# A change to a kernel

A Trainium2 kernel in Tile for eight cores. Each change is traced through the code before it is run; then its result is given, and at the end why.

## The inputs

From the reference program:

~~~python
D_MODEL = 2048
BATCH = 1
SEQ = 256
DEPTH = 1
N_META = 16
N_HEADS = 8
N_KV_HEADS = 2
HEAD_DIM = 128
ATTN_WIDTH = N_HEADS * HEAD_DIM
KV_WIDTH = N_KV_HEADS * HEAD_DIM
N_IDX_HEADS = 16
IDX_DIM = 64
TOPK_MAX = 256
CONV_WIDTH = D_MODEL // 2
CONV_K = 3
D_FF = 5632
ROPE_THETA = 500000.0
ROT_DIV = 4
Q_BLOCK = 128
EPS = 1e-6
kernel_name = "hybrid_dsa_shortconv_macaron_block"
SPLITS = [ATTN_WIDTH, KV_WIDTH, KV_WIDTH, N_IDX_HEADS * IDX_DIM, IDX_DIM, N_IDX_HEADS,
          CONV_WIDTH, CONV_WIDTH, CONV_WIDTH, D_MODEL, D_MODEL]
IN_COLS = int(sum(SPLITS))
SPLIT_POINTS = [int(v) for v in np.cumsum(SPLITS)[:-1]]
_drawn_inputs = setup_float32
def setup_float32(seed: int = 0) -> dict:
    key = jax.random.key(0)
    ks = jax.random.split(key, 20)
    f32 = jnp.float32
    def w(k, shape, fan_in):
        return jax.random.normal(k, shape, f32) * (fan_in ** -0.5)
    def gain(k, shape):
        return 1.0 + 0.02 * jax.random.normal(k, shape, f32)
    L = DEPTH
    return {
        "x": jax.random.normal(ks[0], (BATCH, SEQ, D_MODEL), f32),
        "meta_tokens": jax.random.normal(ks[1], (N_META, D_MODEL), f32),
        "ffn1_norm_g": gain(ks[2], (L, D_MODEL)),
        "ffn1_w_gate": w(ks[3], (L, D_MODEL, D_FF), D_MODEL),
        "ffn1_w_up": w(ks[4], (L, D_MODEL, D_FF), D_MODEL),
        "ffn1_w_down": w(ks[5], (L, D_FF, D_MODEL), D_FF),
        "mix_norm_g": gain(ks[6], (L, D_MODEL)),
        "w_in": w(ks[7], (L, D_MODEL, IN_COLS), D_MODEL),
        "q_norm_g": gain(ks[8], (L, HEAD_DIM)),
        "k_norm_g": gain(ks[9], (L, HEAD_DIM)),
        "conv_w": w(ks[10], (L, CONV_K, CONV_WIDTH), CONV_K),
        "conv_b": 0.01 * jax.random.normal(ks[11], (L, CONV_WIDTH), f32),
        "w_attn_branch": w(ks[12], (L, ATTN_WIDTH, D_MODEL), ATTN_WIDTH),
        "w_conv_branch": w(ks[13], (L, CONV_WIDTH, D_MODEL), CONV_WIDTH),
        "w_out": w(ks[14], (L, D_MODEL, D_MODEL), D_MODEL),
        "ffn2_norm_g": gain(ks[15], (L, D_MODEL)),
        "ffn2_w_gate": w(ks[16], (L, D_MODEL, D_FF), D_MODEL),
        "ffn2_w_up": w(ks[17], (L, D_MODEL, D_FF), D_MODEL),
        "ffn2_w_down": w(ks[18], (L, D_FF, D_MODEL), D_FF),
    }
def setup_float32(seed=0):
    import zlib
    import numpy as np
    out = dict(_drawn_inputs(seed))
    spreads = {}
    factors = {'ffn1_norm_g': 4.243,
     'q_norm_g': 84.061,
     'k_norm_g': 27.85,
     'conv_b': 48.138,
     'ffn2_norm_g': 7.819}
    for name, (base, spread) in spreads.items():
        noise = np.random.default_rng([zlib.crc32(name.encode()), seed]).standard_normal(out[name].shape)
        drawn = base * np.exp(spread * noise) if base else spread * noise
        out[name] = __import__('jax').numpy.asarray(drawn.astype(out[name].dtype))
    for name, factor in factors.items():
        out[name] = (out[name] * factor).astype(out[name].dtype)
    return out
def setup_inputs():
    return {k: jnp.asarray(v).astype(jnp.bfloat16) for k, v in setup_float32(0).items()}
~~~

## The kernel

This version passes the check below. Parts that the changes do not touch are left out, as marked.

~~~python
import ml_dtypes
import numpy as np
import concourse.bass as bass
import concourse.tile as tile
from concourse import mybir
BF = mybir.dt.bfloat16
FH = mybir.dt.float16
F32 = mybir.dt.float32
ACT = mybir.ActivationFunctionType
ALU = mybir.AluOpType
AX = mybir.AxisListType
ALLC = ("core_a", "core_b", "hbm")
T = 272
NM = 16
NT = 256
# ... lines 16 to 22 stand in the diff
        "ffn1_w_up": (None, None, ALLC),
        "ffn1_w_down": (None, ALLC, None),
        "ffn2_w_gate": (None, None, ALLC),
        "ffn2_w_up": (None, None, ALLC),
# ... lines 27 to 31 left out
        "w_attn_branch": (None, None, ALLC),
        "w_conv_branch": (None, None, ALLC),
        "w_out": (None, None, ALLC),
# ... lines 35 to 51 left out
def _tables():
# ... lines 53 to 55 left out
    sel = (p[:, None] % 32 == p[None, :] % 32).astype(np.float32)
# ... lines 57 to 61 left out
    for c in range(8):
# ... lines 63 to 70 left out
        percore.append(np.concatenate([cos, sin, rot, cm], axis=1))
        pcf.append(np.tile(np.array([[kk, 1.0 - kk, EPS * kk + (1.0 - kk), 0.0]], np.float32), (128, 1)))
    bf = np.float16
    return common.astype(bf), np.concatenate(percore, 0).astype(bf), np.concatenate(pcf, 0)
def kernel(tc: tile.TileContext, ins: dict, outs: list) -> None:
# ... lines 76 to 83 left out
    SYNC = mybir.DependencyInfo(mybir.DependencyClass.Sync, mybir.DependencyReason.DATA)
    x = ins["x"][0, :, :]
    out = outs[0][0, :, :]
    w_in = ins["w_in"][0, :, :]
    pid_sp = nc.sync.partition_id()
    pid_dve = nc.vector.partition_id()
    with (
# ... lines 91 to 110 stand in the diff
        xm = sb([16, 2048], BF, "xm", "big1")
        xa = sb([128, 2048], BF, "xa", "s4a")
        xb = sb([128, 2048], BF, "xb", "s4b")
        identb = sb([128, 128], BF, "identb")
        vr1 = sb([16, 128], BF, "vr1")
        vr = sb([10, 128], BF, "vr")
# ... lines 117 to 119 left out
        xs_m = sb([16, 256], BF, "xs_m")
        xs = sb([128, 2, 256], BF, "xs")
        g = nc.gpsimd
        nc.scalar.dma_start(out=identb[:], in_=ident_d[:, :])
        nc.scalar.dma_start(out=vr1[:], in_=ins["ffn1_norm_g"][0, :].rearrange("(k p) -> k p", p=128))
        for i in range(2):
            c = slice(i * 1024, (i + 1) * 1024)
# ... lines 127 to 130 left out
        ident = com[:, 0:128]
        sel = com[:, 128:256]
        rotA, rotI = com[:, 256:384], com[:, 384:512]
        cosA, sinA = com[:, 512:768], com[:, 768:1024]
        cosI, sinI = com[:, 1024:1280], com[:, 1280:1536]
        maskI = com[:, 1536:1540]
        cosK, sinK, rotK, cmask = pct[:, 0:272], pct[:, 272:544], pct[:, 544:672], pct[:, 672:944]
# ... lines 138 to 149 left out
        def gu_weights(f, atag):
            wg, wu = ins[f + "_w_gate"][0, :, :], ins[f + "_w_up"][0, :, :]
            wA, wB = [], []
            for i in range(4):
# ... lines 154 to 156 left out
                wA.append(t)
            if f == "ffn1":
                small_loads()
            for i in range(4):
                t = wp.tile([128, 4, 2, 448], BF, name=f"{f}B{i}", tag=f"wB{i}")
                for s, w in enumerate((wg, wu)):
                    for kk in range(2):
                        r0 = i * 512 + kk * 256
                        wdma(t[:, 2 * kk : 2 * kk + 2, s, :], w[r0 : r0 + 256, 256:704].rearrange("(k p) c -> p k c", p=128))
                wB.append(t)
            wC = ap_.tile([128, 16, 2, 64], BF, name=f"{f}C", tag="kv_all")
# ... lines 168 to 171 left out
        wd1 = []
        for j in range(6):
            n = 128 if j < 5 else 64
            t = wp.tile([n, 2048], BF, name=f"wd1_{j}", tag=f"wd{j}")
# ... lines 176 to 192 stand in the diff
        kva = (1 - hi4) * (1024 + 128 * pid_sp) + hi4 * 2560
        kvb0 = kva + (1 - hi4) * 64
        kva = nc.s_assert_within(kva, 1024, 2560)
# ... lines 196 to 220 stand in the diff
        nc.vector.memset(onesc[:], 1.0 / 2048)
        ones8 = sb([8, 128], FH, "ones8")
        nc.vector.memset(ones8[:], 1.0)
        ones128 = sb([128, 128], FH, "ones128")
# ... lines 225 to 239 stand in the diff
                nc.tensor.transpose(pt[:, o : o + 16], xm[:, k * 128 : (k + 1) * 128], identb[0:16, 0:16])
                nc.tensor.transpose(pt[:, o + 16 : o + 144], xa[:, k * 128 : (k + 1) * 128], identb)
                nc.tensor.transpose(pt[:, o + 144 : o + 272], xb[:, k * 128 : (k + 1) * 128], identb)
            for i in range(2):
                k = k0 + i
                if i:
                    nc.scalar.activation(xT[:, k, :], pt[:, i * T : (i + 1) * T], ACT.Copy, scale=g1T[:, k : k + 1])
                else:
                    nc.vector.tensor_scalar(xT[:, k, :], pt[:, i * T : (i + 1) * T], g1T[:, k : k + 1], None, ALU.mult)
        def groupA(k0):
            for k in range(k0, k0 + 2):
                for s in range(2):
                    for jj in range(2):
                        mm(pA[2 * jj + s][:, 0:T], w1A[k // 4][:, k % 4, s, jj * 128 : (jj + 1) * 128], xT[:, k, :], start=k == 0, stop=k == 15)
        x_tiles(0)
        x_tiles(2)
        for k0 in range(4, 16, 2):
            x_tiles(k0)
            groupA(k0 - 4)
# ... lines 259 to 261 left out
        nc.vector.memset(ssq[:], 1.0)
        for i, (t, n) in enumerate(((xm, 16), (xa, 128), (xb, 128))):
            junk = sb([128, 2048], BF, f"junk{i}", "big0")
            nc.scalar.activation(junk[:n, :], t[:n, :], ACT.Square, accum_out=ssq[:n, i : i + 1])
# ... lines 266 to 272 stand in the diff
            mm(r1p[:, c0 : c0 + n], ones_f[:n, :], dg[:n, :n], start=True, stop=True)
        r1 = sb([128, T], F32, "r1")
        nc.vector.tensor_copy(r1[:], r1p[:, 0:T])
        def swiglu(pg, pu, rg, ru, o, n, N):
            g1 = tmp([128, T], F32, "g1")
            u1 = tmp([128, T], F32, "u1")
            s1 = tmp([128, T], F32, "s1")
            nc.vector.tensor_tensor(g1[:n, :N], pg, rg, ALU.mult)
            nc.scalar.activation(s1[:n, :N], g1[:n, :N], ACT.Silu)
            nc.vector.tensor_tensor(u1[:n, :N], pu, ru, ALU.mult)
            nc.vector.tensor_tensor(o, s1[:n, :N], u1[:n, :N], ALU.mult)
# ... lines 284 to 318 stand in the diff
        g.tensor_scalar(onesK[:], ones128[:], pcf[:, 0:1], None, ALU.mult)
        rotAg = sb([128, 128], FH, "rotAg")
        g.tensor_scalar(rotAg[:], rotA, vT[:, 20:21], None, ALU.mult)
        rotKg = sb([128, 128], FH, "rotKg")
        g.tensor_scalar(rotKg[:], rotK, gke[:], None, ALU.mult)
        cosAg = sb([128, NT], FH, "cosAg")
        g.tensor_scalar(cosAg[:], cosA, vT[:, 20:21], None, ALU.mult)
        cosKg = sb([128, T], FH, "cosKg")
        g.tensor_scalar(cosKg[:], cosK, gke[:], None, ALU.mult)
        rs_srcs = sb([128, 2, 8, T], FH, "rs_src", "xT")
        rs_src = [rs_srcs[:, j] for j in range(2)]
        rsr = [sb([128, 8, T], FH, f"rsr{j}", f"big{j}") for j in range(2)]
        h1all = [sb([128, 8, T], FH, f"h1all{j}") for j in range(2)]
        ss_all = sb([8, 2, T], BF, "ss_all")
        qi_in = sb([128, 8, 32], FH, "qi_in")
        q_in = sb([128, 8, 32], FH, "q_in")
        kv_all = sb([128, 8, T], FH, "kv_all")
        conv_all = sb([128, 8, NT], FH, "conv_all", "s4a")
        o_all = sb([128, 8, NT], FH, "o_all", "s4b")
# ... lines 338 to 345 stand in the diff
                r = sems.pop()
# ... lines 347 to 480 stand in the diff
                maskI.unsqueeze(1).unsqueeze(3).to_broadcast([128, 2, 4, 2]), ALU.mult,
            )
            wsel = sb([128, 2, 2], F32, "wsel")
# ... lines 484 to 512 stand in the diff
                    nc.scalar.activation(rl[:], dp[:, 0:T], ACT.Relu)
                else:
                    nc.vector.tensor_scalar(rl[:], dp[:, 0:T], 0.0, None, ALU.max)
                rls.append(rl)
            for i in range(4):
                mm(iscp[:, 0:T], selw[:, i, :], rls[i][:], start=i == 0, stop=i == 3)
            work = sb([128, T], F32, "work")
            nc.vector.scalar_tensor_tensor(work[:], cmask, BIG, iscp[:, 0:T], ALU.mult, ALU.add)
            for it in range(8):
                m8 = tmp([128, 8], F32, "m8")
                nc.vector.max(out=m8[:], in_=work[:])
# ... lines 524 to 531 stand in the diff
                nc.scalar.copy(zc[:, 0:NT], zt[nm])
                zm = tmp([128, T], F32, "zm")
                g.tensor_tensor(zm[:, 0:NT], zc[:, 0:NT], r2x, ALU.mult)
                th = sb([128, NT], FH, f"th_{nm}")
                nc.scalar.activation(th[:], zm[:, 0:NT], ACT.Tanh, scale=0.5)
# ... lines 537 to 548 stand in the diff
                    nc.tensor.transpose(vp[0:n, kt * 128 : (kt + 1) * 128], kv_all[:, 2 + gg, kt * 128 : kt * 128 + n], ident)
                nc.scalar.copy(v_[:, 0:2, :], vp[:, 0:256].rearrange("p (a b) -> p a b", a=2))
                nc.scalar.copy(v_[0:16, 2, :], vp[0:16, 256:384])
# ... lines 552 to 558 stand in the diff
                nc.scalar.copy(tv[:, 0:NT], yp[:, 0:NT])
                t1_ = tmp([128, T], F32, "tv1", "zm")
                g.tensor_scalar(t1_[:, 0:NT], gates[f"gv{m}"][:], 1.0, None, ALU.add)
                g.tensor_tensor(yc[:, m, :], t1_[:, 0:NT], tv[:, 0:NT], ALU.mult)
            o_s = sb([128, 8, 32], FH, "o_s")
            scale = float(128 ** -0.5)
            for gg in range(2):
                sm = tmp([128, T], F32, "sm")
                nc.vector.scalar_tensor_tensor(sm[:], mb[:], BIG, sps[gg][:, 0:T], ALU.mult, ALU.add)
# ... lines 568 to 570 left out
                nc.vector.tensor_scalar(nb[:], mx[:], -scale, None, ALU.mult)
                P = tmp([128, T], FH, "P")
                sme = tmp([128, 1], F32, "sme")
                nc.scalar.activation(P[:], sm[:], ACT.Exp, bias=nb[:], scale=scale, accum_out=sme[:])
                rs_ = tmp([128, 1], F32, "rs_")
# ... lines 576 to 596 stand in the diff
                nc.vector.scalar_tensor_tensor(t1_[:, 0:NT], gates[f"ga{m}"][:], 1.0, yp[:, 0:NT], ALU.add, ALU.mult)
                mg = tmp([128, NT], FH, "mg", "sq")
                nc.vector.tensor_tensor(mg[:], t1_[:, 0:NT], yc[:, m, :], ALU.add)
                send(mg_all[m][:], mg[:], repeat=AG)
        w2A, w2B, w2C = gu_weights("ffn2", "wi")
        wd2 = []
        for j in range(6):
            n = 128 if j < 5 else 64
            t = wp.tile([n, 8, 256], BF, name=f"wd2_{j}", tag=f"wd{j}")
            for h in range(2):
                wdma(t[:, 4 * h : 4 * h + 4, :], ins["ffn2_w_down"][0, :, :].rearrange("(r f) c -> f r c", r=8)[j * 128 : j * 128 + n, 4 * h : 4 * h + 4, :])
            wd2.append(t)
        h2all = [sb([128, 8, NT], FH, f"h2all{j}", f"big{j}") for j in range(2)]
        ss_all2 = sb([8, 2, T], BF, "ss_all2")
        hid2 = [wp.tile([128 if j < 5 else 64, 8, NT], FH, name=f"hid2_{j}", tag=f"wA{j}" if j < 4 else f"wi{j}") for j in range(6)]
        ot_alls = sb([128, 2, 8, NT], BF, "ot_all", "xT")
        ot_all = [ot_alls[:, t] for t in range(2)]
        so2 = [t[:] for t in (*h2all, ss_all2, *hid2)] + ot_all
        with tc.collective(replica_groups=groups, shared_outs=so2, sems=11) as cc:
            sems = list(cc.sems)
            def send(dst, src, repeat=None, rearrange=None):
# ... lines 618 to 627 stand in the diff
                        mm(wps_[m][:, 0:NT], wo[R // 4][:, (2 * R + j) % 8, m * 128 : (m + 1) * 128], mg_all[j][:, R, :], start=j == 0 and R == 0, stop=j == 1 and R == 7)
            for m in range(2):
                nc.vector.scalar_tensor_tensor(h2f[:, m, :], wps_[m][:, 0:NT], 0.5, h1f[:, m, 16:T], ALU.mult, ALU.add)
                hg = tmp([128, NT], FH, "hg")
                nc.scalar.activation(hg[:], h2f[:, m, :], ACT.Copy, scale=vT[:, 18 + m : 19 + m])
                send(h2all[m][:], hg[:], repeat=AG)
                sq = tmp([128, NT], BF, "sq")
                nc.scalar.activation(sq[:], h2f[:, m, :], ACT.Square)
                mm(ssp2[0:1, 0:NT], onesc[:], sq[:], start=m == 0, stop=m == 1)
                g.tensor_copy(h2b[:, m, :], h2f[:, m, :])
            ss = tmp([1, 2, T], BF, "ss")
# ... lines 639 to 645 stand in the diff
                    k = 2 * R + piece
                    rhs = h2all[piece][:, R, :]
                    st = piece == 0 and R == 0
                    en = piece == 1 and R == 7
# ... lines 650 to 653 left out
                    else:
                        mm(bank[:, 0:NT], w2C[:, k, :, :], rhs, start=st, stop=en)
                        continue
                    mm(bank[:, 0:NT], wt[:, 0, :], rhs, start=st, stop=en, skip_group_check=True)
# ... lines 658 to 664 stand in the diff
            nc.scalar.activation(r3[:], mps[:, 0:NT], ACT.Sqrt, bias=epsc[:])
            nc.vector.reciprocal(r3[:], r3[:])
            for jt in range(6):
                gu2(jt, 1)
                b = banks[jt]
                n = 128 if jt < 5 else 64
                hs = tmp([128, NT], FH, "hs", "hg")
                if jt < 5:
                    swiglu(b[:, 0:NT], b[:, NT : 2 * NT], r3[:], r3[:], hs[:], 128, NT)
                else:
                    swiglu(b[0:64, 0:NT], b[64:128, 0:NT], r3[0:64, :], r3[64:128, :], hs[0:64, :], 64, NT)
                send(hid2[jt][:], hs[0:n, :], repeat=AG)
# ... lines 677 to 683 stand in the diff
                for jt in range(6):
                    n = 128 if jt < 5 else 64
                    for R in range(8):
                        mm(po[:, 0:NT], hid2[jt][0:n, R, ts_], wd2[jt][0:n, R, :], start=False, stop=jt == 5 and R == 7, skip_group_check=True)
                os_ = tmp([128, NT], BF, "os_", "hg")
                nc.scalar.activation(os_[:], po[:, 0:NT], ACT.Copy, scale=0.5)
                send(ot_all[tt], os_[:], repeat=AG)
                nc.sync.dma_start(out=out[ts_, :].rearrange("p (r c) -> p r c", r=8), in_=ot_all[tt])
~~~

## The check

Each version is built for the chip and then run in the instruction-level simulator with its race detector on. The run must end, and the outputs must be finite and agree with the reference within bounds. A version can fail by a data race, a semaphore race, a deadlock, NaN or inf, wrong values, a read of memory that it has not written, or a refusal by the build. The simulator fills memory that was never written with NaN and refuses most reads of bytes that still belong to an earlier tile. Tile gives a tile its slot at its first write; tiles of one tag take their slots in the order in which the code first writes them, while other ready work may be reordered; a deadlock over slots is found when the kernel is built.

## Change 1, to the kernel above

~~~diff
--- before.py
+++ after.py
@@ -16,7 +16,6 @@
 EPS = 1e-6
 BIG = -1e30
 REP = -3e38
-INFLIGHT = 3
 def input_shard_spec():
     return {
         "ffn1_w_gate": (None, None, ALLC),
@@ -91,20 +90,23 @@
         tc.tile_pool(name="wts", bufs=1) as wp,
         tc.tile_pool(name="act", bufs=1) as ap_,
         tc.tile_pool(name="tmp", bufs=2) as tp,
-        tc.psum_pool(name="psum", bufs=8) as pp,
+        tc.psum_pool(name="psum", bufs=1) as pp,
     ):
         def sb(shape, dt, name, tag=None):
             return ap_.tile(shape, dt, name=name, tag=tag or name)
         def tmp(shape, dt, name, tag=None, bufs=None):
             kw = {} if bufs is None else {"bufs": bufs}
             return tp.tile(shape, dt, name=name, tag=tag or name, **kw)
-        def ps(name, dt=F32):
-            return pp.tile([128, 512 if dt == F32 else 1024], dt, name=name, tag="ps")
+        def ps(name, dt=F32, bank=0):
+            return pp.tile([128, 512 if dt == F32 else 1024], dt, name=name, tag=f"b{bank}")
         hist = []
-        def wdma(o, i):
+        window = [6]
+        def wdma(o, i, after=None):
             d = nc.sync.dma_start(out=o, in_=i)
-            if len(hist) >= INFLIGHT:
-                tc.add_manual_dep(d.ins, hist[-INFLIGHT].ins.name, SYNC, reason="weight stream window")
+            if len(hist) >= window[0]:
+                tc.add_manual_dep(d.ins, hist[-window[0]].ins.name, SYNC, reason="weight stream window")
+            if after is not None:
+                tc.add_manual_dep(d.ins, after.ins.name, SYNC, reason="weight stream gate")
             hist.append(d)
             return d
         mm = nc.tensor.matmul
@@ -176,17 +178,16 @@
             for c in range(0, 2048, 1024):
                 wdma(t[:, c : c + 1024], ins["ffn1_w_down"][0, j * 128 : j * 128 + n, c : c + 1024])
             wd1.append(t)
-        def win_tile(name, lo, width, tag):
+        def win_tile(name, lo, width, tag, after=None):
             n = 16 * 128 // width
             ts = []
             for i in range(0, 16, n):
                 t = wp.tile([128, n, width], BF, name=f"{name}{i}", tag=tag[len(ts)])
                 for h in range(0, n, n // 2):
                     r0 = (i + h) * 128
-                    wdma(t[:, h : h + n // 2, :], w_in[r0 : r0 + n * 64, bass.ds(lo, width)].rearrange("(k p) c -> p k c", p=128))
+                    wdma(t[:, h : h + n // 2, :], w_in[r0 : r0 + n * 64, bass.ds(lo, width)].rearrange("(k p) c -> p k c", p=128), after)
                 ts.append(t)
             return lambda k, c0: ts[k // n][:, k % n, c0 : c0 + 128]
-        w_qi = win_tile("w_qi", 1536 + pid_sp * 128, 128, ["wi0"])
         w_kvt = wp.tile([128, 16, 128], BF, name="w_kv", tag="wi1")
         w_kv = lambda k, c0: w_kvt[:, k, :]
         hi4 = pid_sp >> 2
@@ -196,25 +197,11 @@
         kvb = nc.s_assert_within(kvb0, 1024, 2560)
         for s, lo in enumerate((kva, kvb)):
             wdma(w_kvt[:, :, s * 64 : (s + 1) * 64], w_in[:, bass.ds(lo, 64)].rearrange("(k p) c -> p k c", p=128))
+        w_qi = win_tile("w_qi", 1536 + pid_sp * 128, 128, ["wi0"])
         w_wi = wp.tile([128, 16, 16], BF, name="w_wi")
         wdma(w_wi[:], w_in[:, 2624:2640].rearrange("(k p) c -> p k c", p=128))
         w_q = win_tile("w_q", pid_sp * 128, 128, ["wi2"])
         w_xc = win_tile("w_xc", 2640 + pid_sp * 128, 128, ["wi3"])
-        w_gc = win_tile("w_gc", 4688 + pid_sp * 128, 128, ["wi4"])
-        w_gb = win_tile("w_gb", 3664 + pid_sp * 128, 128, ["wi5"])
-        w_ga = win_tile("w_ga", 5712 + pid_sp * 256, 256, ["wA0", "wA1"])
-        w_gv = win_tile("w_gv", 7760 + pid_sp * 256, 256, ["wA2", "wA3"])
-        wcb = wp.tile([128, 8, 256], BF, name="wcb", tag="wd0")
-        for h in range(2):
-            wdma(wcb[:, 4 * h : 4 * h + 4, :], ins["w_conv_branch"][0, h * 512 : h * 512 + 512, :].rearrange("(k p) c -> p k c", p=128))
-        wab = wp.tile([128, 8, 256], BF, name="wab", tag="wd1")
-        for h in range(2):
-            wdma(wab[:, 4 * h : 4 * h + 4, :], ins["w_attn_branch"][0, h * 512 : h * 512 + 512, :].rearrange("(k p) c -> p k c", p=128))
-        wo = [wp.tile([128, 8, 256], BF, name=f"wo{i}", tag=f"wd{2 + i}") for i in range(2)]
-        for i in range(2):
-            for h in range(2):
-                r0 = i * 1024 + h * 512
-                wdma(wo[i][:, 4 * h : 4 * h + 4, :], ins["w_out"][0, r0 : r0 + 512, :].rearrange("(k p) c -> p k c", p=128))
         ones_f = sb([128, 128], F32, "ones_f")
         nc.vector.memset(ones_f[:], 1.0)
         onesc = sb([128, 1], BF, "onesc")
@@ -225,15 +212,15 @@
         nc.vector.memset(ones128[:], 1.0 / 128)
         epsc = sb([128, 1], F32, "epsc")
         nc.vector.memset(epsc[:], EPS)
-        gps = ps("gps", BF)
+        gps = ps("gps", BF, bank=7)
         nc.tensor.transpose(gps[:, 0:16], vr1[:, :], identb[0:16, 0:16])
         g1T = sb([128, 16], F32, "g1T")
         nc.vector.tensor_copy(g1T[:], gps[:, 0:16])
         xT = sb([128, 16, T], FH, "xT")
         hid = sb([128, 6, T], FH, "hid")
-        pA = [ps(f"f1a{i}") for i in range(4)]
+        pA = [ps(f"f1a{i}", bank=i) for i in range(4)]
         def x_tiles(k0):
-            pt = ps(f"xt{k0}", BF)
+            pt = ps(f"xt{k0}", BF, bank=4 + k0 // 2 % 4)
             for i in range(2):
                 k = k0 + i
                 o = i * T
@@ -266,7 +253,7 @@
         rt = sb([128, 3], F32, "rt")
         nc.scalar.activation(rt[:], ssq[:], ACT.Sqrt, bias=epsc[:], scale=1.0 / 2048)
         nc.vector.reciprocal(rt[:], rt[:])
-        r1p = ps("r1p")
+        r1p = ps("r1p", bank=4)
         for i, (n, c0) in enumerate(((16, 0), (128, 16), (128, 144))):
             dg = tmp([128, 128], F32, "dgx", "dgp")
             nc.vector.tensor_scalar(dg[:n, :n], identb[:n, :n], rt[:n, i : i + 1], None, ALU.mult)
@@ -284,35 +271,26 @@
         for jj in range(2):
             swiglu(pA[2 * jj][:, 0:T], pA[2 * jj + 1][:, 0:T], r1[:], r1[:], hid[:, jj, :], 128, T)
         for jj in range(2):
-            pg, pu = ps(f"f1g{jj}"), ps(f"f1u{jj}")
+            pg, pu = ps(f"f1g{jj}", bank=(5, 7)[jj]), ps(f"f1u{jj}", bank=(6, 0)[jj])
             for s, p_ in enumerate((pg, pu)):
                 for k in range(16):
                     mm(p_[:, 0:T], w1B[k // 4][:, k % 4, s, jj * 128 : (jj + 1) * 128], xT[:, k, :], start=k == 0, stop=k == 15)
             swiglu(pg[:, 0:T], pu[:, 0:T], r1[:], r1[:], hid[:, 2 + jj, :], 128, T)
-        ph = ps("f1h")
+        ph = ps("f1h", bank=1)
         for k in range(16):
             mm(ph[:, 0:T], w1B[k // 4][:, k % 4, 0, 256:384], xT[:, k, :], start=k == 0, stop=k == 15)
-        pu4 = ps("f1u4")
+        pu4 = ps("f1u4", bank=2)
         for k in range(16):
             mm(pu4[:, 0:T], w1B[k // 4][:, k % 4, 1, 256:384], xT[:, k, :], start=k == 0, stop=k == 15)
         swiglu(ph[:, 0:T], pu4[:, 0:T], r1[:], r1[:], hid[:, 4, :], 128, T)
-        p5 = ps("f1h5")
+        p5 = ps("f1h5", bank=3)
         for k in range(16):
             mm(p5[:, 0:T], w1C[:, k, :, :], xT[:, k, :], start=k == 0, stop=k == 15)
         swiglu(p5[0:64, 0:T], p5[64:128, 0:T], r1[0:64, :], r1[64:128, :], hid[0:64, 5, :], 64, T)
-        vps = ps("vps", BF)
+        vps = ps("vps", BF, bank=4)
         nc.tensor.transpose(vps[:, 0:10], vr[:, :], identb[0:10, 0:10])
         vT = sb([128, 26], F32, "vT")
         nc.vector.tensor_copy(vT[:, 16:26], vps[:, 0:10])
-        xsT = sb([128, 2, T], F32, "xsT")
-        xsp = ps("xsp", BF)
-        for m in range(2):
-            o = m * T
-            c = slice(m * 128, (m + 1) * 128)
-            nc.tensor.transpose(xsp[:, o : o + 16], xs_m[:, c], identb[0:16, 0:16])
-            nc.tensor.transpose(xsp[:, o + 16 : o + 144], xs[:, 0, c], identb)
-            nc.tensor.transpose(xsp[:, o + 144 : o + 272], xs[:, 1, c], identb)
-        nc.scalar.copy(xsT[:].rearrange("p a t -> p (a t)"), xsp[:, 0 : 2 * T])
         gke = sb([128, 1], F32, "gke")
         g.tensor_scalar(gke[:], vT[:, 21:22], pcf[:, 0:1], pcf[:, 1:2], ALU.mult, ALU.add)
         onesK = sb([128, 128], FH, "onesK")
@@ -338,8 +316,6 @@
         mg_all = [sb([128, 8, NT], FH, f"mg_all{j}") for j in range(2)]
         h1f = sb([128, 2, T], F32, "h1f")
         so = [rsr[0][:], rsr[1][:], h1all[0][:], h1all[1][:], ss_all[:], qi_in[:], q_in[:], kv_all[:], conv_all[:], o_all[:], mg_all[0][:], mg_all[1][:]]
-        def finish_norm(cc, sems, N, hf, g_off, h_all, ss_dst, sspos, col0, name):
-            pass
         with tc.collective(replica_groups=groups, shared_outs=so, sems=12) as cc:
             sems = list(cc.sems)
             def send(dst, src, repeat=None, rearrange=None):
@@ -347,134 +323,167 @@
                 inc = cc.remote_dma_broadcast_einops(dst, src, remote_sem=r, repeat=repeat, rearrange=rearrange)
                 cc.wait_inc(r, inc, acquire=[dst])
             AG, A2A = "R p f -> S p R f", "R p S f -> S p R f"
-            ssp = None
-            for j in range(2):
-                for S in range(8):
-                    m = 2 * S + j
-                    pd = ps(f"pd{m}")
-                    for kt in range(6):
-                        n = 128 if kt < 5 else 64
-                        mm(pd[:, 0:T], wd1[kt][:, m * 128 : (m + 1) * 128], hid[0:n, kt, :], start=kt == 0, stop=kt == 5)
-                    if S % 2:
-                        nc.scalar.activation(rs_src[j][:, S, :], pd[:, 0:T], ACT.Copy, scale=0.5)
-                    else:
-                        nc.vector.tensor_scalar(rs_src[j][:, S, :], pd[:, 0:T], 0.5, None, ALU.mult)
-                send(rsr[j][:], rs_src[j], rearrange=A2A)
-            ssp = ps("ssp")
-            for j in range(2):
-                a4 = sb([128, 4, T], F32, f"a4_{j}", "a4")
-                nc.vector.tensor_tensor(a4[:], rsr[j][:, 0:4, :], rsr[j][:, 4:8, :], ALU.add)
-                nc.vector.tensor_tensor(a4[:, 0:2, :], a4[:, 0:2, :], a4[:, 2:4, :], ALU.add)
-                nc.vector.tensor_tensor(a4[:, 0, :], a4[:, 0, :], a4[:, 1, :], ALU.add)
-                nc.vector.tensor_tensor(h1f[:, j, :], a4[:, 0, :], xsT[:, j, :], ALU.add)
+            def down(j, S):
+                m = 2 * S + j
+                pd = ps(f"pd{m}", bank=(8 * j + S) % 5)
+                for kt in range(6):
+                    n = 128 if kt < 5 else 64
+                    mm(pd[:, 0:T], wd1[kt][:, m * 128 : (m + 1) * 128], hid[0:n, kt, :], start=kt == 0, stop=kt == 5)
+                if S % 2 or j:
+                    nc.scalar.activation(rs_src[j][:, S, :], pd[:, 0:T], ACT.Copy, scale=0.5)
+                else:
+                    nc.vector.tensor_scalar(rs_src[j][:, S, :], pd[:, 0:T], 0.5, None, ALU.mult)
+            ssp = ps("ssp", bank=5)
+            sqs, red_first = [], []
+            def reduce_h1(j):
+                red = ps(f"red{j}", bank=6 + j)
+                c = slice(j * 128, (j + 1) * 128)
+                mm(red[:, 0:16], xs_m[:, c], identb[0:16, 0:16], start=True, stop=False, skip_group_check=True)
+                for a in range(2):
+                    mm(red[:, 16 + 128 * a : 144 + 128 * a], xs[:, a, c], identb[:], start=False, stop=False, skip_group_check=True)
+                for r in range(8):
+                    f = mm(red[:, 0:T], ident, rsr[j][:, r, :], start=False, stop=r == 7, skip_group_check=True)
+                    if r == 0:
+                        red_first.append(f)
                 hg = tmp([128, T], FH, "hg")
-                nc.scalar.activation(hg[:], h1f[:, j, :], ACT.Copy, scale=vT[:, 16 + j : 17 + j])
+                nc.scalar.activation(hg[:], red[:, 0:T], ACT.Copy, scale=vT[:, 16 + j : 17 + j])
                 send(h1all[j][:], hg[:], repeat=AG)
                 sq = tmp([128, T], BF, "sq")
-                nc.scalar.activation(sq[:], h1f[:, j, :], ACT.Square)
-                mm(ssp[0:1, 0:T], onesc[:], sq[:], start=j == 0, stop=j == 1)
+                nc.scalar.activation(sq[:], red[:, 0:T], ACT.Square)
+                nc.vector.tensor_copy(h1f[:, j, :], red[:, 0:T])
+                sqs.append(sq)
+            for S in range(8):
+                down(0, S)
+            send(rsr[0][:], rs_src[0], rearrange=A2A)
+            for S in range(5):
+                down(1, S)
+            reduce_h1(0)
+            for S in range(5, 8):
+                down(1, S)
+            send(rsr[1][:], rs_src[1], rearrange=A2A)
+            zt = {}
+            plan = {}
+            def zbank(bank, *items):
+                first = True
+                for name, N, t0, w, c0 in items:
+                    o = 0 if first else 256
+                    plan[name] = (bank, o, N, t0, w, c0, first)
+                    zt[name] = bank[:, o : o + N]
+                    first = False
+            def project(name, js):
+                bank, o, N, t0, w, c0, first = plan[name]
+                for j in js:
+                    for R in range(8):
+                        f = mm(
+                            bank[:, o : o + N], w(2 * R + j, c0), h1all[j][:, R, t0 : t0 + N],
+                            start=first and j == 0 and R == 0, stop=j == 1 and R == 7, skip_group_check=True,
+                        )
+                return f
+            zbank(ps("z_kv", bank=1), ("kv", T, 0, w_kv, 0))
+            zbank(ps("z_qiq", bank=0), ("qi", NT, 16, w_qi, 0), ("q", NT, 16, w_q, 0))
+            zbank(ps("z_xc", bank=2), ("xc", 258, 14, w_xc, 0))
+            for nm in ("kv", "qi", "q", "xc"):
+                project(nm, (0,))
+            reduce_h1(1)
+            for j in range(2):
+                mm(ssp[0:1, 0:T], onesc[:], sqs[j][:], start=j == 0, stop=j == 1)
             ss = tmp([1, 2, T], BF, "ss")
             nc.vector.tensor_copy(ss[:, 0, :], ssp[0:1, 0:T])
             nc.vector.tensor_tensor(ss[:, 1, :], ssp[0:1, 0:T], ss[:, 0, :], ALU.subtract)
             send(ss_all[:], ss[:], repeat="R p a f -> S (R p) a f")
-            zt = {}
-            bank_a, bank_kv = ps("z_qiq"), ps("z_kv")
-            bank_xc, bank_gc = ps("z_xc"), ps("z_gc")
-            bank_b, bank_c, bank_d = ps("z_gbga"), ps("z_gagv"), ps("z_gv")
-            plan = [
-                ("qi", bank_a, 0, NT, 16, w_qi, 0, True),
-                ("kv", bank_kv, 0, T, 0, w_kv, 0, True),
-                ("q", bank_a, 256, NT, 16, w_q, 0, False),
-                ("xc", bank_xc, 0, 258, 14, w_xc, 0, True),
-                ("gc", bank_gc, 0, 258, 14, w_gc, 0, True),
-                ("gb", bank_b, 0, NT, 16, w_gb, 0, True),
-                ("ga0", bank_b, 256, NT, 16, w_ga, 0, False),
-                ("ga1", bank_c, 0, NT, 16, w_ga, 128, True),
-                ("gv0", bank_c, 256, NT, 16, w_gv, 0, False),
-                ("gv1", bank_d, 0, NT, 16, w_gv, 128, True),
-            ]
-            for name, bank, o, N, t0, w, c0, first in plan:
-                zt[name] = bank[:, o : o + N]
-            def project(name, j):
-                for nm, bank, o, N, t0, w, c0, first in plan:
-                    if nm != name:
-                        continue
-                    for R in range(8):
-                        mm(
-                            bank[:, o : o + N], w(2 * R + j, c0), h1all[j][:, R, t0 : t0 + N],
-                            start=first and j == 0 and R == 0, stop=j == 1 and R == 7, skip_group_check=True,
-                        )
-            for p_ in plan:
-                project(p_[0], 0)
-            mps = ps("mps")
+            after = red_first[0]
+            w_gc = win_tile("w_gc", 4688 + pid_sp * 128, 128, ["wi4"], after)
+            zbank(ps("z_gc", bank=3), ("gc", 258, 14, w_gc, 0))
+            h1owns = sb([128, 2, 8, 4, 32], FH, "h1own", "a4")
+            h1own = [h1owns[:, j] for j in range(2)]
+            def own_rows(j):
+                src = h1all[j][:, :, bass.ds(pid_dve * 32 + 16, 32)]
+                for rep in range(4):
+                    nc.vector.tensor_copy(h1own[j][:, :, rep, :], src)
+            own_rows(0)
+            project("gc", (0,))
+            kv1 = project("kv", (1,))
+            after = kv1
+            window[0] = 3
+            w_gb = win_tile("w_gb", 3664 + pid_sp * 128, 128, ["wi5"], after)
+            w_ga = win_tile("w_ga", 5712 + pid_sp * 256, 256, ["wA0", "wA1"])
+            w_gv = win_tile("w_gv", 7760 + pid_sp * 256, 256, ["wA2", "wA3"])
+            wcb = wp.tile([128, 8, 256], BF, name="wcb", tag="wd0")
+            for h in range(2):
+                wdma(wcb[:, 4 * h : 4 * h + 4, :], ins["w_conv_branch"][0, h * 512 : h * 512 + 512, :].rearrange("(k p) c -> p k c", p=128))
+            wab = wp.tile([128, 8, 256], BF, name="wab", tag="wd1")
+            for h in range(2):
+                wdma(wab[:, 4 * h : 4 * h + 4, :], ins["w_attn_branch"][0, h * 512 : h * 512 + 512, :].rearrange("(k p) c -> p k c", p=128))
+            wo = [wp.tile([128, 8, 256], BF, name=f"wo{i}", tag=f"wd{2 + i}") for i in range(2)]
+            for i in range(2):
+                for h in range(2):
+                    r0 = i * 1024 + h * 512
+                    wdma(wo[i][:, 4 * h : 4 * h + 4, :], ins["w_out"][0, r0 : r0 + 512, :].rearrange("(k p) c -> p k c", p=128))
+            zbank(ps("z_gbga", bank=4), ("gb", NT, 16, w_gb, 0), ("ga0", NT, 16, w_ga, 0))
+            project("qi", (1,))
+            mps = ps("mps", bank=5)
             for a in range(2):
                 mm(mps[:, 0:T], ones8[:], ss_all[:, a, :], start=a == 0, stop=a == 1)
             r2 = sb([128, T], F32, "r2")
             nc.scalar.activation(r2[:], mps[:, 0:T], ACT.Sqrt, bias=epsc[:])
             nc.vector.reciprocal(r2[:], r2[:])
             r2x = r2[:, 16:T]
-            h1owns = sb([128, 2, 8, 4, 32], FH, "h1own", "a4")
-            h1own = [h1owns[:, j] for j in range(2)]
-            for j in range(2):
-                src = h1all[j][:, :, bass.ds(pid_dve * 32 + 16, 32)]
-                for rep in range(4):
-                    nc.vector.tensor_copy(h1own[j][:, :, rep, :], src)
-            project("qi", 1)
-            project("kv", 1)
-            project("q", 1)
-            wps = ps("wps")
-            for j in range(2):
-                for R in range(8):
-                    mm(wps[:, 0:16], h1own[j][:, R, :, :], w_wi[:, 2 * R + j, :], start=j == 0 and R == 0, stop=j == 1 and R == 7)
+            project("q", (1,))
+            Zk = sb([128, T], FH, "Zk")
+            nc.vector.tensor_tensor(Zk[:], zt["kv"], r2[:], ALU.mult)
             Zi = sb([128, NT], FH, "Zi")
             nc.vector.tensor_tensor(Zi[:], zt["qi"], r2x, ALU.mult)
-            Zk = sb([128, T], FH, "Zk")
-            nc.vector.tensor_tensor(Zk[:], zt["kv"], r2[:], ALU.mult)
             Zq = sb([128, NT], FH, "Zq")
             nc.vector.tensor_tensor(Zq[:], zt["q"], r2x, ALU.mult)
             sqk = sb([128, T], BF, "sqk")
             nc.scalar.activation(sqk[:], Zk[:], ACT.Square)
             sqq = sb([128, NT], BF, "sqq")
             nc.scalar.activation(sqq[:], Zq[:], ACT.Square)
-            project("xc", 1)
-            rp = ps("rp_i")
+            t1k = tmp([128, T], F32, "rt1", "g1")
+            g.tensor_tensor(t1k[:], Zk[:], cosKg[:], ALU.mult)
+            t1i = tmp([128, T], F32, "rt1", "g1")
+            g.tensor_tensor(t1i[:, :NT], Zi[:], cosI, ALU.mult)
+            project("xc", (1,))
+            rp2 = ps("rp_k", bank=6)
+            mm(rp2[:, 0:T], rotKg[:], Zk[:], start=True, stop=True)
+            rp = ps("rp_i", bank=7)
             mm(rp[:, 0:NT], rotI, Zi[:], start=True, stop=True)
-            t1 = tmp([128, T], F32, "rt1", "g1")
-            t2 = tmp([128, T], F32, "rt2", "u1")
-            nc.gpsimd.tensor_tensor(t1[:, :NT], Zi[:], cosI, ALU.mult)
-            nc.vector.tensor_tensor(t2[:, :NT], rp[:, 0:NT], sinI, ALU.mult)
-            qi_s = sb([128, 8, 32], FH, "qi_s")
-            nc.vector.tensor_tensor(qi_s[:].rearrange("p a b -> p (a b)"), t1[:, :NT], t2[:, :NT], ALU.add)
-            send(qi_in[:], qi_s[:], rearrange=A2A)
-            rp2, rp3 = ps("rp_k"), ps("rp_k2")
-            mm(rp2[:, 0:T], rotKg[:], Zk[:], start=True, stop=True)
+            rp3 = ps("rp_k2", bank=5)
             mm(rp3[:, 0:T], onesK[:], sqk[:], start=True, stop=True)
             rk = tmp([128, T], F32, "rk", "s1")
             nc.scalar.activation(rk[:], rp3[:, 0:T], ACT.Sqrt, bias=pcf[:, 2:3])
+            t2 = tmp([128, T], F32, "rt2", "u1")
+            nc.vector.tensor_tensor(t2[:, :NT], rp[:, 0:NT], sinI, ALU.mult)
+            qi_s = sb([128, 8, 32], FH, "qi_s")
+            nc.vector.tensor_tensor(qi_s[:].rearrange("p a b -> p (a b)"), t1i[:, :NT], t2[:, :NT], ALU.add)
+            send(qi_in[:], qi_s[:], rearrange=A2A)
+            t2 = tmp([128, T], F32, "rt2", "u1")
+            nc.vector.tensor_tensor(t2[:], rp2[:, 0:T], sinK, ALU.mult)
             nc.vector.reciprocal(rk[:], rk[:])
-            t1 = tmp([128, T], F32, "rt1", "g1")
+            nc.vector.tensor_tensor(t1k[:], t1k[:], t2[:], ALU.add)
+            kv_s = sb([128, T], FH, "kv_s")
+            nc.vector.tensor_tensor(kv_s[:], t1k[:], rk[:], ALU.mult)
+            send(kv_all[:], kv_s[:], repeat=AG)
+            t1q = tmp([128, T], F32, "rt1", "g1")
+            g.tensor_tensor(t1q[:, :NT], Zq[:], cosAg[:], ALU.mult)
+            project("gc", (1,))
+            rpq = ps("rp_q", bank=7)
+            mm(rpq[:, 0:NT], rotAg[:], Zq[:], start=True, stop=True, skip_group_check=True)
+            mm(rpq[:, NT : 2 * NT], ones128[:], sqq[:], start=False, stop=True, skip_group_check=True)
+            rq = tmp([128, T], F32, "rk", "s1")
+            nc.scalar.activation(rq[:, :NT], rpq[:, NT : 2 * NT], ACT.Sqrt, bias=epsc[:])
             t2 = tmp([128, T], F32, "rt2", "u1")
-            nc.gpsimd.tensor_tensor(t1[:], Zk[:], cosKg[:], ALU.mult)
-            nc.vector.tensor_tensor(t2[:], rp2[:, 0:T], sinK, ALU.mult)
-            nc.vector.tensor_tensor(t1[:], t1[:], t2[:], ALU.add)
-            kv_s = sb([128, T], FH, "kv_s")
-            nc.vector.tensor_tensor(kv_s[:], t1[:], rk[:], ALU.mult)
-            send(kv_all[:], kv_s[:], repeat=AG)
-            project("gc", 1)
-            rp4, rp5 = ps("rp_q"), ps("rp_q2")
-            mm(rp4[:, 0:NT], rotAg[:], Zq[:], start=True, stop=True)
-            mm(rp5[:, 0:NT], ones128[:], sqq[:], start=True, stop=True)
-            rq = tmp([128, T], F32, "rk", "s1")
-            nc.scalar.activation(rq[:, :NT], rp5[:, 0:NT], ACT.Sqrt, bias=epsc[:])
+            nc.vector.tensor_tensor(t2[:, :NT], rpq[:, 0:NT], sinA, ALU.mult)
             nc.vector.reciprocal(rq[:, :NT], rq[:, :NT])
-            t1 = tmp([128, T], F32, "rt1", "g1")
-            t2 = tmp([128, T], F32, "rt2", "u1")
-            nc.gpsimd.tensor_tensor(t1[:, :NT], Zq[:], cosAg[:], ALU.mult)
-            nc.vector.tensor_tensor(t2[:, :NT], rp4[:, 0:NT], sinA, ALU.mult)
-            nc.vector.tensor_tensor(t1[:, :NT], t1[:, :NT], t2[:, :NT], ALU.add)
+            nc.vector.tensor_tensor(t1q[:, :NT], t1q[:, :NT], t2[:, :NT], ALU.add)
             q_s = sb([128, 8, 32], FH, "q_s")
-            nc.vector.tensor_tensor(q_s[:].rearrange("p a b -> p (a b)"), t1[:, :NT], rq[:, :NT], ALU.mult)
+            nc.vector.tensor_tensor(q_s[:].rearrange("p a b -> p (a b)"), t1q[:, :NT], rq[:, :NT], ALU.mult)
             send(q_in[:], q_s[:], rearrange=A2A)
+            own_rows(1)
+            wps = ps("wps", bank=6)
+            for j in range(2):
+                for R in range(8):
+                    mm(wps[:, 0:16], h1own[j][:, R, :, :].rearrange("p a b -> p (a b)"), w_wi[:, 2 * R + j, :], start=j == 0 and R == 0, stop=j == 1 and R == 7)
             w_sb = sb([128, 2, 4, 2], F32, "w_sb")
             nc.vector.tensor_tensor(
                 w_sb[:], wps[:, 0:16].rearrange("p (g i q) -> p g i q", g=2, i=4),
@@ -484,29 +493,27 @@
             nc.vector.tensor_reduce(wsel[:], w_sb[:].rearrange("p g i q -> p g q i"), AX.X, ALU.add)
             selw = sb([128, 4, 128], FH, "selw")
             for i in range(4):
-                g.tensor_scalar(selw[:, i, :], sel, wsel[:, i // 2, i % 2 : i % 2 + 1], None, ALU.mult)
-            project("gb", 1)
+                nc.vector.tensor_scalar(selw[:, i, :], sel, wsel[:, i // 2, i % 2 : i % 2 + 1], None, ALU.mult)
+            project("gb", (0, 1))
             ca = tmp([128, T], F32, "ca", "g1")
             nc.vector.tensor_tensor(ca[:, 0:258], zt["xc"], r2[:, 14:T], ALU.mult)
             nc.vector.tensor_tensor(ca[:, 0:258], zt["gc"], ca[:, 0:258], ALU.mult)
             cp = tmp([128, T], F32, "cp", "u1")
-            g.tensor_tensor(cp[:, 0:258], ca[:, 0:258], r2[:, 14:T], ALU.mult)
+            nc.vector.tensor_tensor(cp[:, 0:258], ca[:, 0:258], r2[:, 14:T], ALU.mult)
+            cg = tmp([128, T], F32, "cg", "zm")
+            nc.vector.tensor_tensor(cg[:, 0:NT], zt["gb"], r2x, ALU.mult)
             cy = tmp([128, T], F32, "cy", "s1")
             g.tensor_scalar(cy[:, 0:NT], cp[:, 2:258], vT[:, 24:25], vT[:, 25:26], ALU.mult, ALU.add)
             nc.vector.scalar_tensor_tensor(cy[:, 0:NT], cp[:, 1:257], vT[:, 23:24], cy[:, 0:NT], ALU.mult, ALU.add)
             nc.vector.scalar_tensor_tensor(cy[:, 0:NT], cp[:, 0:256], vT[:, 22:23], cy[:, 0:NT], ALU.mult, ALU.add)
-            cg = tmp([128, T], F32, "cg", "g1")
-            nc.vector.tensor_tensor(cg[:, 0:NT], zt["gb"], r2x, ALU.mult)
             conv_s = sb([128, NT], FH, "conv_s")
             g.tensor_tensor(conv_s[:], cy[:, 0:NT], cg[:, 0:NT], ALU.mult)
             send(conv_all[:], conv_s[:], repeat=AG)
-            project("ga0", 1)
-            project("ga1", 1)
-            iscp = ps("iscp")
+            iscp = ps("iscp", bank=3)
             rls = []
             for i in range(4):
                 gg, qq = i // 2, i % 2
-                dp = ps(f"dots{i}")
+                dp = ps(f"dots{i}", bank=(5, 6, 7, 2)[i])
                 mm(dp[:, 0:T], qi_in[64 * qq : 64 * qq + 64, 4 * gg : 4 * gg + 4, :], kv_all[64 * qq : 64 * qq + 64, 4, :], start=True, stop=True)
                 rl = sb([128, T], FH, f"rl{i}")
                 if i % 2:
@@ -524,8 +531,10 @@
                 nc.vector.match_replace(out=work[:], in_to_replace=m8[:], in_values=work[:], imm_value=REP)
             mb = sb([128, T], F32, "mb")
             nc.vector.scalar_tensor_tensor(mb[:], work[:], -2e38, cmask, ALU.is_gt, ALU.max)
-            project("gv0", 1)
-            project("gv1", 1)
+            zbank(ps("z_gagv", bank=1), ("ga1", NT, 16, w_ga, 128), ("gv0", NT, 16, w_gv, 0))
+            zbank(ps("z_gv", bank=0), ("gv1", NT, 16, w_gv, 128))
+            for nm in ("ga0", "ga1", "gv0", "gv1"):
+                project(nm, (0, 1))
             gates = {}
             for nm in ("ga0", "ga1", "gv0", "gv1"):
                 zc = tmp([128, T], F32, "zc")
@@ -537,12 +546,12 @@
                 gates[nm] = th
             sps = []
             for gg in range(2):
-                sp_ = ps(f"sc{gg}")
+                sp_ = ps(f"sc{gg}", bank=5 + gg)
                 mm(sp_[:, 0:T], q_in[:, 4 * gg : 4 * gg + 4, :], kv_all[:, gg, :], start=True, stop=True)
                 sps.append(sp_)
             vsb = []
             for gg in range(2):
-                vp = ps(f"vp{gg}", FH)
+                vp = ps(f"vp{gg}", FH, bank=(7, 2)[gg])
                 v_ = sb([128, 3, 128], FH, f"vsb{gg}")
                 for kt in range(3):
                     n = 128 if kt < 2 else 16
@@ -552,7 +561,7 @@
                 vsb.append(v_)
             yc = sb([128, 2, NT], F32, "yc")
             for m in range(2):
-                yp = ps(f"yc{m}")
+                yp = ps(f"yc{m}", bank=(3, 2)[m])
                 for h in range(8):
                     mm(yp[:, 0:NT], wcb[:, h, m * 128 : (m + 1) * 128], conv_all[:, h, :], start=h == 0, stop=h == 7)
                 tv = tmp([128, T], F32, "tv", "zc")
@@ -576,21 +585,21 @@
                 nc.vector.reciprocal(rs_[:], sme[:])
                 dg = tmp([128, 128], FH, "dgp")
                 nc.vector.tensor_scalar(dg[:], ident, rs_[:], None, ALU.mult)
-                tp_ = ps(f"ptp{gg}")
+                tp_ = ps(f"ptp{gg}", bank=(7, 0)[gg])
                 PT = tmp([128, 3, 128], FH, "PT")
                 for kt in range(3):
                     n = 128 if kt < 2 else 16
                     mm(tp_[0:n, kt * 128 : (kt + 1) * 128], P[:, kt * 128 : kt * 128 + n], dg[:], start=True, stop=True)
                 nc.scalar.copy(PT[:, 0:2, :], tp_[:, 0:256].rearrange("p (a b) -> p a b", a=2))
                 nc.vector.tensor_copy(PT[0:16, 2, :], tp_[0:16, 256:384])
-                op = ps(f"op{gg}")
+                op = ps(f"op{gg}", bank=(1, 4)[gg])
                 for kt in range(3):
                     n = 128 if kt < 2 else 16
                     mm(op[:, 0:128], vsb[gg][0:n, kt, :], PT[0:n, kt, :], start=kt == 0, stop=kt == 2)
                 nc.scalar.copy(o_s[:, 4 * gg : 4 * gg + 4, :].rearrange("p a b -> p (a b)"), op[:, 0:128])
             send(o_all[:], o_s[:].rearrange("p a b -> p (a b)"), repeat=AG)
             for m in range(2):
-                yp = ps(f"ya{m}")
+                yp = ps(f"ya{m}", bank=(5, 6)[m])
                 for h in range(8):
                     mm(yp[:, 0:NT], wab[:, h, m * 128 : (m + 1) * 128], o_all[:, :, h * 32 : (h + 1) * 32], start=h == 0, stop=h == 7)
                 t1_ = tmp([128, T], F32, "mt", "zc")
@@ -618,10 +627,10 @@
                 r = sems.pop()
                 inc = cc.remote_dma_broadcast_einops(dst, src, remote_sem=r, repeat=repeat, rearrange=rearrange)
                 cc.wait_inc(r, inc, acquire=[dst])
-            wps_ = [ps(f"wo{m}") for m in range(2)]
+            wps_ = [ps(f"wo{m}", bank=6 + m) for m in range(2)]
             h2f = sb([128, 2, NT], F32, "h2f")
             h2b = sb([128, 2, NT], FH, "h2b")
-            ssp2 = ps("ssp2")
+            ssp2 = ps("ssp2", bank=5)
             for j in range(2):
                 for m in range(2):
                     for R in range(8):
@@ -639,7 +648,7 @@
             nc.vector.tensor_copy(ss[:, 0, 0:NT], ssp2[0:1, 0:NT])
             nc.vector.tensor_tensor(ss[:, 1, 0:NT], ssp2[0:1, 0:NT], ss[:, 0, 0:NT], ALU.subtract)
             send(ss_all2[:, :, 0:NT], ss[:, :, 0:NT], repeat="R p a f -> S (R p) a f")
-            banks = [ps(f"f2_{j}") for j in range(6)]
+            banks = [ps(f"f2_{j}", bank=j) for j in range(6)]
             def gu2(jt, piece):
                 bank = banks[jt]
                 for R in range(8):
@@ -658,7 +667,7 @@
                     mm(bank[:, NT : 2 * NT], wt[:, 1, :], rhs, start=False, stop=en, skip_group_check=True)
             for jt in range(6):
                 gu2(jt, 0)
-            mps = ps("mps2")
+            mps = ps("mps2", bank=6)
             for a in range(2):
                 mm(mps[:, 0:NT], ones8[:], ss_all2[:, a, 0:NT], start=a == 0, stop=a == 1)
             r3 = sb([128, NT], F32, "r3")
@@ -677,7 +686,7 @@
             id2 = sb([128, 128], FH, "id2")
             nc.vector.tensor_scalar(id2[:], ident, 2.0, None, ALU.mult)
             for tt in range(2):
-                po = ps(f"po{tt}")
+                po = ps(f"po{tt}", bank=7 - tt)
                 ts_ = slice(tt * 128, (tt + 1) * 128)
                 for m in range(2):
                     mm(po[:, m * 128 : (m + 1) * 128], h2b[:, m, ts_], id2[:], start=m == 0, stop=False, skip_group_check=True)
~~~

### Trace

1. Hunks in order.
 - `INFLIGHT` goes; `window = [6]` replaces it. `wdma` gains `after`.
 - The PSUM pool becomes `bufs=1` with tags `b0` to `b7`, and every `ps` call names a bank.
 - `w_kv` loads before `w_qi`. The loads of `w_gc`, `w_gb`, `w_ga`, `w_gv`, `wcb`, `wab` and `wo` move into the first collective.
 - `xsT` and the `a4` adds go. `reduce_h1` accumulates x and eight `rsr` slices on TensorE in banks 6 and 7.
 - `down` uses banks `(8 * j + S) % 5`. `zbank`/`project` replace the plan list.
 - The rope code is reordered, and q's two products share one bank, `rp_q`.
 - `selw` and `cp` move to VectorE; `cg` takes tag `zm`; the gate projections move after the top-k.
 - The second collective only gains bank numbers.

2. PSUM capacity. A tile is 512 F32 or 1024 two-byte elements, 2048 bytes. Eight tags of one buffer give 8 banks, 16 KiB per partition, exactly what the Trainium skill gives. It fits.

3. Could a bank's next tile be written in code before the previous tile's last reader, making a slot cycle? Early part:
 - `x_tiles`: k0=0 gives 4, k0=2 gives 5, k0=6 gives 7 (after `gps`, already copied), k0=8 gives 4 again, k0=14 gives 7. Each `pt` is read inside its own call.
 - `pA` holds 0 to 3. `r1p` takes 4 after xt8. `f1g0`/`f1u0` take 5/6.
 - `f1g1`/`f1u1` take 7/0; f1a0 in bank 0 was read by the first swiglu.
 - `f1h`, `f1u4`, `f1h5` take 1, 2, 3, whose pA tiles were read by both earlier swiglus. `vps` takes 4 after r1p was copied.
 - `down`: j=0 gives 0,1,2,3,4,0,1,2; j=1 gives 3,4,0,1,2,3,4,0. Each is drained in its call.

4. Later part of the same question, each tile with its predecessor's reader:
 - Bank 0: pd15, `z_qiq` (Zi, Zq), `z_gv` (zc), `ptp1`, `f2_0`.
 - Bank 1: pd, `z_kv` (Zk), `z_gagv` (zc), `op0`, `f2_1`.
 - Bank 2: `z_xc` (ca), `dots3`, `vp1`, `yc1`, `f2_2`.
 - Bank 3: `z_gc` (ca), `iscp` (work), `yc0`, `f2_3`.
 - Bank 4: `z_gbga` (cg, then zc), `op1`, `f2_4`.
 - Bank 5: `ssp` (ss), `mps` (r2), `rp_k2` (rk), `dots0`, `sc0` (sm), `ya0`, `ssp2`, `f2_5`.
 - Bank 6: `red0`, `rp_k`, `wps` (w_sb), `dots1`, `sc1`, `ya1`, `wo0`, `mps2`, `po1`.
 - Bank 7: `red1`, `rp_i`, `rp_q`, `dots2`, `vp0`, `ptp0`, `wo1`, `po0`.
 Every reader precedes the next first write in code. `ps("z_gbga", bank=4)` is called early, but its first write is `project("gb", (0, 1))`, after all pd tiles. `ps("ssp", bank=5)` is likewise written only after `reduce_h1(1)`. No cycle appears.

5. Does `reduce_h1` compute h1? `mm(red[:, 0:16], xs_m[:, c], identb[0:16, 0:16], start=True...)` has stationary [16,128] and moving [16,16], so the output is [128,16], x transposed. M=128 covers all four quadrants, so start clears the bits of the whole bank, by the Trainium skill's PSUM page. The xs products for a=0 and 1 land in 16:144 and 144:272 on clear bits and overwrite. Then r=0 to 7 add `rsr[j][:, r, :]` over 0:272 with bits set. The old sum was the same eight slices plus `xsT`, with no scale. F32 accumulation keeps the precision. The readers are two ACT reads and one DVE copy to `h1f`; Tile serialises two engines in one bank.

6. Does a bank's start erase a neighbour in the z banks?
 - `z_qiq`: "qi" (0,) starts at j=0, R=0; "q" (0,) has first False and writes 256:512 on clear bits; both j=1 rounds add.
 - `z_gbga`: gb (0,1) starts and completes, cg reads it, then ga0 writes columns 256:512 without start, on bits that gb's start cleared.
 - `z_gagv`: ga1 starts before gv0, by the loop order "ga0","ga1","gv0","gv1".
 - kv, xc, gc and gv1 each start alone in their bank.
 - `rpq`: the rotation starts in 0:256, the mean square follows with `start=False` in 256:512.
 All of these are TensorE writes to one tile, kept in queue order.

7. Are all operands written before use? h1all[0] is acquired by the send inside `reduce_h1(0)` before any (0,) projection; h1all[1] before any (1,). `w_gc` is bound before its `zbank`, and `w_ga`/`w_gv` before theirs. `mps` reads `ss_all` after its acquire. `own_rows(1)` fills `h1own[1]` before `wps`; `own_rows(0)` filled the other half. The flattened stationary [128,(4 32)] is contiguous.

8. Semaphores. Sends: rsr0, h1all0, rsr1, h1all1, ss, qi, kv, q, conv, o, mg0, mg1, which is 12 against `sems=12`, one pop each. Could h1all0 before rsr1 lock the cores? Each core issues rsr0 before needing any rsr0 data, and every core has the same order. No wait depends on a later send of a peer.

9. DMA gates. `w_gc` waits on `red_first[0]`, the r=0 matmul of `reduce_h1(0)`; `w_gb` waits on `kv1`, the value `project` returns. Both instructions precede the DMA in code and need no later weight: kv uses `w_kv`, loaded earlier. When the window drops from 6 to 3, `hist[-3]` is still an earlier DMA. These edges point backward, so no cycle. The reused tags: `wA0` to `wA3` were last read by groupA and `wd0` to `wd3` by `down`, all earlier in code, with Tile ordering the overwrite. Shapes match: `w_ga` is two tiles of 8 x 256 with halves of 512 rows; `w_gc` is one tile of 16 x 128 with halves of 1024 rows.

10. Temporary slots, two per tag. `g1`: t1k, t1i, t1q, ca; t1q needs one free slot of the two, and the last reads of t1k (`kv_s`) and t1i (`qi_s`) are both earlier. `u1`: three t2 tiles, then cp, each consumed before the second next one. `s1`: rk, rq, cy. `sq`: two tiles live at once in `sqs`, exactly two slots; the next user, `mg`, comes after the ssp matmuls. `zm`: cg is read by `conv_s` before the second zm. `hg` has two uses.

11. Legality. GpSimd takes only SBUF: Zk, cosKg, Zi, cosI, Zq, cosAg, cy, cg. The PSUM reads of qi, kv, gb and rpq are on VectorE or ScalarE, one PSUM input each; `ca` reads xc and gc in separate instructions. `selw` has an F32 [P,1] scalar. SBUF shrinks: `xsT` goes, and tag `a4` falls from 4352 to 4096 bytes. Whether an omitted line names `INFLIGHT` cannot be seen; its only printed use is replaced.

12. Weighing. No printed line leaves a cycle, an uncovered read or a lost partial sum. The riskiest new access is the `red` accumulation mixing x in three column pieces with eight full-width adds; `start=True` on the first piece closes it by clearing the whole bank's bits. The remaining doubt is the moved weight gates inside the collective and the single-buffer bank order. The forecast is that the version should pass.

Verdict before the run: it passes the check (chance of passing: 82 in 100).

### Result

The version passed the check.

## Why change 1 passed

A near version deadlocked:

~~~text
concourse.bass_interp.DeadlockException: Deadlock detected!
Tile xt8_366 (needed by I-367, InstMatmult from kernel.py::231) is waiting for a slot of tag 'b1' of pool 'psum' (bufs=1); all of that tag's slots are held by f1a0_310.
Tile xt12_400 (needed by I-401, InstMatmult from kernel.py::231) is waiting for a slot of tag 'b3' of pool 'psum' (bufs=1); all of that tag's slots are held by f1a2_312.
Tile xt10_383 (needed by I-384, InstMatmult from kernel.py::231) is waiting for a slot of tag 'b2' of pool 'psum' (bufs=1); all of that tag's slots are held by f1a1_311.
[cut]
~~~

From that version to this one (the hunks that bear on the fault; 2 others are left out):

~~~diff
--- before.py
+++ after.py
@@ -98,9 +98,5 @@
             kw = {} if bufs is None else {"bufs": bufs}
             return tp.tile(shape, dt, name=name, tag=tag or name, **kw)
-        rr = [0]
-        def ps(name, dt=F32, bank=None):
-            if bank is None:
-                bank = rr[0] % 8
-                rr[0] += 1
+        def ps(name, dt=F32, bank=0):
             return pp.tile([128, 512 if dt == F32 else 1024], dt, name=name, tag=f"b{bank}")
         hist = []
@@ -217,5 +213,5 @@
         epsc = sb([128, 1], F32, "epsc")
         nc.vector.memset(epsc[:], EPS)
-        gps = ps("gps", BF)
+        gps = ps("gps", BF, bank=7)
         nc.tensor.transpose(gps[:, 0:16], vr1[:, :], identb[0:16, 0:16])
         g1T = sb([128, 16], F32, "g1T")
@@ -223,7 +219,7 @@
         xT = sb([128, 16, T], FH, "xT")
         hid = sb([128, 6, T], FH, "hid")
-        pA = [ps(f"f1a{i}") for i in range(4)]
+        pA = [ps(f"f1a{i}", bank=i) for i in range(4)]
         def x_tiles(k0):
-            pt = ps(f"xt{k0}", BF)
+            pt = ps(f"xt{k0}", BF, bank=4 + k0 // 2 % 4)
             for i in range(2):
                 k = k0 + i
~~~

The easiest place to break is the loop that interleaves `x_tiles(k0)` with `groupA(k0 - 4)`. The four `pA` tiles stay live from the first `groupA` matmul until the swiglus read them, after k=15. Those matmuls need every `xT` slice, so every `xt` tile must get a bank before the `pA` tiles are released.

Here `pA` takes banks 0 to 3, and `bank=4 + k0 // 2 % 4` gives the eight `xt` tiles 4,5,6,7,4,5,6,7. Each reuse waits only for the two scaled copies out of an earlier `xt` tile; xt6, which takes bank 7 after `gps`, waits for the copy to `g1T`.

The near version counted with `rr[0] % 8`: gps b0, f1a0 to f1a3 b1 to b4, xt0 b5, xt2 b6, xt4 b7, xt6 b0, xt8 b1, xt10 b2, xt12 b3. The lines of the message that are shown name these pairs: xt8 with f1a0, xt10 with f1a1, xt12 with f1a2. f1a0 cannot be released until `groupA` consumes k=8 to 15, whose first slices come from xt8: a cycle found at build.

The deciding rule, from the message and the check's text: with `bufs=1`, a tag's next tile waits until its holder is released. Before the change, one tag "ps" with `bufs=8` let an `xt` tile take any freed slot, so the four held `pA` tiles left others free.

On a chip. No chip run of this version is shown, and a pass in the simulator leaves that open.

The trace in hindsight. The forecast was right. Step 3 decided it: it set `pA` on 0 to 3 and the `xt` tiles on 4 to 7, which is the separation the near version lacked, though it did not spell out that `groupA` holds all four `pA` tiles across the loop. Step 4 covered the later banks.

One statement is false, in step 10: "`hg` has two uses". Two is the first collective's count; the printed code has twelve uses of that tag, with two `hg`, six `hs` and two `os_` in the second. The slip changes nothing.

The pass settles, for build and simulator, the doubts about the weight gates, the single-buffer bank order and any unseen use of `INFLIGHT`; only the last of these rested on left-out lines.

To carry over. When a PSUM pool of interchangeable slots becomes one-slot tags, list the accumulators held open across a loop and check that no tile feeding them that is first written while they are held open is given one of their banks.
